# A change to a kernel

A Trainium2 kernel in raw Bass for eight cores. Each change is traced through the code before it is run; then its result is given, and at the end why.

## The inputs

From the reference program:

~~~python
D_MODEL = 1024
BATCH = 1
SEQ = 2048
DEPTH = 1
CHUNK = 64
HEAD_DIM = 64
N_HEADS_A = 8
KV_A = 2
GROUP_A = N_HEADS_A // KV_A
WINDOW = 128
WINDOW_CHUNKS = WINDOW // CHUNK
N_HEADS_B = 8
Q_BLOCK = 128
WIDTH_A = N_HEADS_A * HEAD_DIM
WIDTH_B = N_HEADS_B * HEAD_DIM
MIX_WIDTH = WIDTH_A + WIDTH_B
D_FF = ((8 * D_MODEL + 3 * 256 - 1) // (3 * 256)) * 256
SPLITS = (WIDTH_A, KV_A * HEAD_DIM, KV_A * HEAD_DIM, WIDTH_B, WIDTH_B, WIDTH_B, N_HEADS_B)
IN_COLS = sum(SPLITS)
EPS = 1e-6
ATTN_SCALE = HEAD_DIM ** -0.5
NEG_INF = -1e30
kernel_name = 'hybrid_swa_sink_fox_adaln_block'
_drawn_inputs = setup_inputs
def setup_inputs(seed: int = 0) -> dict:
    key = jax.random.key(seed)
    ks = jax.random.split(key, 16)
    nrm = jax.random.normal
    D = D_MODEL
    return {
        'x': nrm(ks[0], (BATCH, SEQ, D), jnp.float32),
        'c': nrm(ks[1], (BATCH, D), jnp.float32),
        'w_ada': nrm(ks[2], (DEPTH, D, 6 * D), jnp.float32) * D ** -0.5,
        'b_ada': 0.02 * nrm(ks[3], (DEPTH, 6 * D), jnp.float32),
        'g_norm_mix': 1.0 + 0.02 * nrm(ks[4], (DEPTH, D), jnp.float32),
        'w_in': nrm(ks[5], (DEPTH, D, IN_COLS), jnp.float32) * D ** -0.5,
        'b_forget': jax.random.uniform(ks[6], (DEPTH, N_HEADS_B), jnp.float32, 1.0, 4.0),
        'sinks': 0.5 * nrm(ks[7], (DEPTH, N_HEADS_A), jnp.float32),
        'g_grp_a': 1.0 + 0.02 * nrm(ks[8], (DEPTH, WIDTH_A), jnp.float32),
        'g_grp_b': 1.0 + 0.02 * nrm(ks[9], (DEPTH, WIDTH_B), jnp.float32),
        'w_out': nrm(ks[10], (DEPTH, MIX_WIDTH, D), jnp.float32) * MIX_WIDTH ** -0.5,
        'g_norm_ffn': 1.0 + 0.02 * nrm(ks[11], (DEPTH, D), jnp.float32),
        'w_gate_up': nrm(ks[12], (DEPTH, D, 2 * D_FF), jnp.float32) * D ** -0.5,
        'w_down': nrm(ks[13], (DEPTH, D_FF, D), jnp.float32) * D_FF ** -0.5,
        'g_final': 1.0 + 0.02 * nrm(ks[14], (D,), jnp.float32),
    }
def setup_inputs(seed=0):
    import zlib
    import numpy as np
    out = dict(_drawn_inputs(seed))
    spreads = {}
    factors = {'g_norm_mix': 4.794,
     'sinks': 8.0,
     'g_grp_a': 7.115,
     'g_grp_b': 7.728,
     'g_norm_ffn': 4.846,
     'g_final': 2.917}
    for name, (base, spread) in spreads.items():
        noise = np.random.default_rng([zlib.crc32(name.encode()), seed]).standard_normal(out[name].shape)
        drawn = base * np.exp(spread * noise) if base else spread * noise
        out[name] = __import__('jax').numpy.asarray(drawn.astype(out[name].dtype))
    for name, factor in factors.items():
        out[name] = (out[name] * factor).astype(out[name].dtype)
    return out
~~~

## The kernel

This version passes the check below. Parts that the changes do not touch are left out, as marked.

~~~python
from contextlib import ExitStack
import concourse.bass as bass
from concourse import mybir
from concourse.alu_op_type import AluOpType as ALU
F32 = mybir.dt.float32
F32R = mybir.dt.float32r
ACT = mybir.ActivationFunctionType
AXX = mybir.AxisListType.X
CORES = 8
P = 128
D = 1024
S = 2048
HD = 64
HA, KVA, HB = 8, 2, 8
# ... lines 15 to 17 left out
EPS = 1e-6
SCALE = HD ** -0.5
INV_SCALE = 8.0
NEG = -1e30
DT = D // P
# ... lines 23 to 29 left out
OWN = 2 * P
GROUP = 4 * P
HALF = 2 * P
NG = S // GROUP
NPAIR = HB // 2
# ... lines 35 to 37 left out
V_BADA, V_GMIX, V_GFFN, V_GGRP = 0, 16, 24, 32
V_ROWS = 40
RAW, MISC = 3, 3
# ... lines 41 to 48 left out
        self.ones = self.sbuf("ones", [P, P])
        self.eps = self.sbuf("eps", [P, 1])
        self.cols = self.sbuf("cols", [P, V_ROWS])
        self.mod = self.sbuf("mod", [P, 48])
        self.c_act = self.sbuf("c_act", [P, DT])
        self.a_mix = self.sbuf("a_mix", [P, DT])
# ... lines 55 to 71 left out
class Plan:
    TILES_V = 6
    def __init__(self):
# ... lines 75 to 81 left out
        tick = {job: n for n, job in enumerate(self.dense)}
        base = [tick["v", g, 0, 0] for g in range(NG)]
        self.base = base
        self.units = [("a", 0, j, s) for j in range(4) for s in range(2)]
        at = [tick["va", 1] + u for u in range(8)]
# ... lines 87 to 131 left out
        NT = max(max(c_at), len(self.dense) - 1) + 2
        extra = {n: [] for n in range(NT)}
        loads = {n: [] for n in range(NT)}
        place = 0
        for n in range(3, len(U)):
            place = max(place, self.w_free[n] + 1)
            extra[place].append(("w", n))
            if n + RAW < len(U):
                loads[place + 1].append(("raw", n + RAW))
# ... lines 141 to 155 stand in the diff
            for i in range(2):
                extra[hl + i].append(("hl", n, i))
            if n + 2 < self.NH:
                loads[hl + 3].append(("x", n + 2))
        self.slot_free = {3: tick["va", 2], 4: tick["q", 7]}
# ... lines 161 to 176 stand in the diff
        self.gates_at = {base[g] + 6: g for g in range(NG)}
        for g in range(NG):
            extra[base[g] + 4].append(("fd", g))
            loads[base[g] + 6].append(("nf", g))
        for u, (kind, g, p, s) in enumerate(self.units):
# ... lines 182 to 187 left out
        for v, first in enumerate((base[0] + 9, base[1] + 3, base[2] + 8, base[3] + 2)):
            for i in range(DT):
                n = v * DT + i
                extra[first + i].append(("lp", n))
                if n + MISC < NLATE:
                    loads[first + i + 1].append(("late_in", n + MISC))
            self.late_sum_at[first + DT] = v
# ... lines 195 to 201 stand in the diff
        out = []
        for k in range(NT):
            if 0 < k <= len(self.dense):
                out.append(("ev", k - 1))
# ... lines 206 to 220 left out
        self.items = out
        self.acc = ["tab", "scale", "shift", ("shift_end", 0), ("shift_end", 1)]
        for item in out:
# ... lines 224 to 237 left out
        self.A = {job: n for n, job in enumerate(self.acc)}
def stage_mix(k, d, y, gate_row, ahead, base):
    nc = k.nc
    plan = Plan()
    A, NU, units, dense = plan.A, plan.NU, plan.units, plan.dense
    NACC = 3
    NSLOT = 3
    N_ADA, ADA_RING = 2 * DT, 10
    top = [base]
    def at(name, shape, dt=F32, offset=None):
        size = 4
        for n in shape[1:]:
            size *= n
        if offset is None:
            offset = top[0]
            top[0] = -(-(offset + size) // 32) * 32
        return nc.alloc_sbuf_tensor_at(name, shape, dt, offset=offset)
    xs = [at(f"x_half{s}", [P, DT, HALF]) for s in range(2)]
# ... lines 256 to 261 stand in the diff
        h_lo.append(at(f"h_lo{s}", [P, DT, HALF], F32R))
    halo_hi = at("halo_hi", [P, DT, P], F32R, offset=h_at + 2 * DT * HALF * 4)
    halo_lo = at("halo_lo", [P, DT, P], F32R, offset=h_at + 2 * DT * HALF * 4 + DT * P * 4)
    q_b = at("q_b", [P, NPAIR, 2, OWN], F32R)
    acc0 = at("ada_sum", [P, 2 * D], offset=top[0])
    bias = [at(f"bias{s}", [P, 2, GROUP]) for s in range(3)]
# ... lines 268 to 289 left out
    lsoft = at("forget_soft", [P, HB, 4])
    before = at("forget_before", [P, HB, 4])
    total = at("forget_total", [P, HB])
    del8 = at("forget_step", [P, NG, HB])
# ... lines 294 to 300 stand in the diff
    with ExitStack() as st:
        acc = k.banks("p_acc", NACC, st)
        sc = k.banks("p_sc", 2, st)
# ... lines 304 to 310 stand in the diff
    ada_in, raw_in, x_in, st_in = k.sems("ada_in", ADA_RING), k.sems("raw_in", RAW), k.sems("x_in", 2), k.sems("st_in", MISC)
    bias_in, rr_in, late_in = k.sems("bias_in", 3), k.sems("rr_in", 2), k.sems("late_in", MISC)
    LAST_ST = plan.stats[-1][0] + 4
    a_view = d["w_ada"].rearrange("o (p t) n -> p (o t) n", t=DT)
    hi_jobs = [n for n, job in enumerate(plan.acc) if job[0] in ("q", "ka", "va", "v", "k")]
# ... lines 316 to 321 stand in the diff
            return halo_hi, halo_lo, w
        return h_hi[slot], h_lo[slot], w
    def rr_part(n):
        kind, g, w, slot = plan.halves[n]
# ... lines 326 to 350 left out
    def job_out(job, bank):
        if job[0] == "q":
            dst = q_a if job[1] < 4 else q_b
# ... lines 354 to 364 left out
        cols = slice(x * HALF, (x + 1) * HALF)
# ... lines 366 to 370 left out
    def readers_done(eng, job):
        if job[0] == "k" and (job[1] or job[2] >= 2):
            g, p = (job[1], job[2] - 2) if job[2] >= 2 else (job[1] - 1, job[2] + 2)
            eng.wait_ge(E["s_done"], max(u for u, unit in enumerate(units) if unit[0:3] == ("b", g, p)) + 1)
# ... lines 375 to 382 left out
    with nc.Block() as block:
        @block.sync
        def _(sp):
            def load_x(n):
                kind, g, w, _ = plan.halves[n]
                src = d["x_halo"] if kind == "halo" else d["x_half"][0 if kind == "own" else n - 1]
                if n >= 2:
                    if n - 2 < plan.FAST:
                        sp.wait_ge(E["lo_f"], (n - 1) * DT)
                    else:
                        sp.wait_ge(E["h_lo_slow"], 2 * slow_index(n - 2) + 2)
                sp.dma_start(xs[n % 2][:, :, 0:w], src.rearrange("p (t n) -> p t n", t=DT)).then_inc(x_in[n % 2], 16)
# ... lines 395 to 401 stand in the diff
                sp.dma_start(raw[n % RAW][:, 0:DT * unit_width(n)], raw_src(n)).then_inc(raw_in[n % RAW], 16)
            def load_ada(s):
                if s >= ADA_RING:
                    sp.wait_ge(E["ada_acc"], s - ADA_RING + 1)
# ... lines 406 to 420 stand in the diff
                    sp.wait_ge(E["scaled"], 4 * DT)
                elif g == 4:
                    sp.wait_ge(E["t1"], 2)
                src = d["rs_rows"][g, 0:n, :].rearrange("n p -> (n p)").partition_broadcast(P)
                sp.dma_start(rr[g % 2][:, 0:n * P], src).then_inc(rr_in[g % 2], 16)
            def load_late(n):
                v, t = divmod(n, DT)
                if n >= MISC:
                    sp.wait_ge(E["late_acc"], n - MISC + 1)
                col = plan.LATE[v] * D
                sp.dma_start(misc[n % MISC][:, :], a_view[:, t, col:col + D]).then_inc(late_in[n % MISC], 16)
            def load_bias(u):
# ... lines 433 to 435 left out
                if kind == "a":
                    src, dst = d["band"][s, j], bias[u % 3][:, :, 0:2 * P]
                else:
                    src, dst = d["nf_rows"][g, 2 * j:2 * j + 2, :].partition_broadcast(P), bias[u % 3][:, :, :]
# ... lines 440 to 487 stand in the diff
                elif item[0] == "rsave":
                    save_rstd(item[1])
                elif item[0] == "rload":
                    load_rstd(item[1])
# ... lines 492 to 504 left out
                elif item[0] == "late0" or item[0] == "late1" and item[1] < 3:
# ... lines 506 to 508 left out
                    sp.dma_start(late[0:1, :], d["b_ada"][:, col:col + D]).then_inc(E["late_in_row"], 16)
                    if v == 0:
                        sp.wait_ge(E["sq_done"], LAST_ST)
                        for n in range(MISC):
                            load_late(n)
            sp.wait_ge(E["h_lo_slow"], 2 * (plan.NH - plan.FAST))
            sp.dma_start(ahead.raw0[:, 0:KG * D].rearrange("p (t c) -> p t c", c=D),
# ... lines 516 to 522 stand in the diff
                nc.gpsimd.tensor_tensor(w_lo[:, slot, :, 0:w], raw_part(n), f32(w_hi[:, slot, :, 0:w]), ALU.subtract)\
                  .then_inc(E["w_lo"], 1)
            for n in range(3):
                low_w(n)
            for item in plan.items:
                if item[0] == "w":
                    low_w(item[1])
                elif item[0] == "t1":
# ... lines 531 to 537 stand in the diff
                    _, n, i = item
                    hh, hl, w = h_parts(n)
                    rows = slice(i * DT // 2, (i + 1) * DT // 2)
                    pool.wait_ge(E["h_hi_slow"], 2 * slow_index(n) + i + 1)
                    nc.gpsimd.tensor_tensor(hl[:, rows, :], xs[n % 2][:, rows, :], f32(hh[:, rows, :]), ALU.subtract)\
                      .then_inc(E["h_lo_slow"], 1)
                elif item[0] == "mk":
                    u = item[1]
                    pool.wait_ge(bias_in[u % 3], load_count(u, 3))
                    pool.wait_ge(E["mask_in"], 16 * (units[u][1] + 1))
                    nc.gpsimd.tensor_tensor(bias[u % 3][:, :, :], bias[u % 3][:, :, :],
                                            mask[:, :].unsqueeze(1).to_broadcast([P, 2, GROUP]), ALU.add).then_inc(E["masked"], 1)
                elif item[0] == "late0" or item[0] == "late1" and item[1] < 3:
# ... lines 551 to 553 left out
                    else:
                        last = ("l", v - 1, 0 if plan.LATE[v - 1] in (3, 4) else 1)
                        pool.wait_ge(E["job_free"], A[last] + 1)
                    nc.gpsimd.memset(late[:, :], 0.0).then_inc(E["late_cleared"], 1)
        @block.tensor
        def _(pe):
            def bank_of(n):
                if n >= NACC:
                    pe.wait_ge(E["job_free"], n - NACC + 1)
                return acc[n % NACC]
            def columns(n, w, count):
                bank = bank_of(n)
                for i in range(count):
                    last = nc.tensor.matmul(bank[:, i:i + 1], w[:, i * P:(i + 1) * P], k.ones[:, 0:1], start=True, stop=True)
# ... lines 568 to 579 stand in the diff
            columns(A["shift"], acc0[:, 0:D], DT)
            pe.wait_ge(ada_in[(N_ADA - 1) % ADA_RING], load_count(N_ADA - 1, ADA_RING))
            for part in range(2):
                bank = bank_of(A["shift_end", part])
# ... lines 584 to 586 left out
                last.then_inc(E["job_done"], 1)
# ... lines 588 to 593 left out
            def job(tick):
# ... lines 595 to 610 left out
                elif job[0] == "va":
# ... lines 612 to 614 left out
                    cols = slice(i * P, (i + 1) * P)
                    hh, hl = (own_hi[:, :, cols], own_lo[:, :, cols]) if i < 2 else (halo_hi[:, :, :], halo_lo[:, :, :])
# ... lines 617 to 619 left out
                elif job[0] == "v":
                    _, g, pn, b = job
                    hh, hl, n_half = group_half(g, b // 2)
# ... lines 623 to 626 left out
                    cols = slice(b % 2 * P, (b % 2 + 1) * P)
# ... lines 628 to 631 left out
                else:
                    _, g, p, x = job
                    hh, hl, n_half = group_half(g, x)
# ... lines 635 to 641 left out
            def scores(u):
# ... lines 643 to 645 left out
                cols = slice(s * P, (s + 1) * P)
                if kind == "a":
                    pe.wait_ge(E["job_free"], max(A["q", j], A["ka",]) + 1)
                    for i, (qp, kp) in enumerate(((0, 0), (0, 1), (1, 0))):
                        for hd in range(2):
                            rows = slice(hd * HD, (hd + 1) * HD)
                            keys = k_a[rows, kp, :].rearrange("p (b c) -> p b c", c=P)[:, s::2 - s, :]
                            last = nc.tensor.matmul(sc[hd][:, 0:2 * P], q_a[rows, j, qp, cols], keys, start=i == 0, stop=i == 2)
                else:
                    pe.wait_ge(E["job_free"], max(A["q", 4 + j], A["k", g, j, 1]) + 1)
                    for i, (qp, kp) in enumerate(((0, 0), (0, 1), (1, 0))):
                        for hd in range(2):
                            rows = slice(hd * HD, (hd + 1) * HD)
# ... lines 659 to 661 left out
            def transposes(q):
                u, hd = plan.pieces[q]
                if units[u][0] == "a":
                    pe.wait_ge(E["e_done"], 2 * u + 2)
                    src = [prob[u % 2][:, i // 2, i % 2 * P:(i % 2 + 1) * P] for i in range(4)]
                else:
                    pe.wait_ge(E["e_done"], 2 * u + hd + 1)
                    src = [prob[u % 2][:, hd, i * P:(i + 1) * P] for i in range(4)]
# ... lines 670 to 708 left out
                nc.tensor.matmul(bank[:, P:P + HB], k.ones[:, :], total[:, :], start=True, stop=True).then_inc(E["job_done"], 1)
# ... lines 710 to 718 left out
            for item in plan.items:
                if item[0] == "job":
                    job(item[1])
                elif item[0] == "rt":
                    rows_of_rstd(item[1], bank_of(A["rt", item[1]])).then_inc(E["job_done"], 1)
# ... lines 724 to 736 left out
        def _(act):
            def square(b):
                act.wait_ge(st_in[b % MISC], load_count(b, MISC))
                nc.scalar.activation(misc[b % MISC][:, :], misc[b % MISC][:, :], ACT.Square, accum_out=ss[:, b:b + 1])\
# ... lines 741 to 749 stand in the diff
                act.wait_ge(raw_in[n % RAW], load_count(n, RAW))
                if plan.w_free[n] is not None:
                    act.wait_ge(E["job_done"], A[dense[plan.w_free[n]]] + 1)
                nc.scalar.activation(w_hi[:, slot, :, 0:w], raw_part(n), ACT.Copy).then_inc(E["w_hi"], 1)
            def high_fast(n, rows=range(DT)):
                hh, _, w = h_parts(n)
                if n in plan.slot_free:
                    act.wait_ge(E["job_done"], A[dense[plan.slot_free[n]]] + 1)
                for t in rows:
                    act.wait_ge(E["scaled"], n * DT + t + 1)
                    if n == 0:
                        act.wait_ge(E["job_free"], A["shift_end", t // (DT // 2)] + 1)
                    nc.scalar.activation(hh[:, t, 0:w], xs[n % 2][:, t, 0:w], ACT.Identity, bias=k.mod[:, t:t + 1])\
                       .then_inc(E["hi_f"], 1)
            nc.scalar.preload_act_table_set("silu_and_others")
# ... lines 765 to 782 stand in the diff
                elif item[0] == "rs":
                    root(item[1])
# ... lines 785 to 791 stand in the diff
                    for t in range(2 * i, 2 * i + 2):
                        last = nc.scalar.activation(xs[n % 2][:, t, :], xs[n % 2][:, t, :], ACT.Identity, bias=k.mod[:, t:t + 1],
                                                    scale=k.a_mix[:, t:t + 1])
                    last.then_inc(E["h32"], 1)
                elif item[0] == "hl":
                    _, n, i = item
                    rows = slice(i * DT // 2, (i + 1) * DT // 2)
                    act.wait_ge(E["h32"], 4 * (slow_index(n) + 1))
                    act.wait_ge(E["job_done"], A[dense[plan.slot_free[n]]] + 1)
                    nc.scalar.activation(h_parts(n)[0][:, rows, :], xs[n % 2][:, rows, :], ACT.Copy).then_inc(E["h_hi_slow"], 1)
                elif item[0] == "ev":
                    n = A[dense[item[1]]]
                    src, hi, _ = job_out(dense[item[1]], acc[n % NACC])
                    readers_done(act, dense[item[1]])
                    act.wait_ge(E["job_done"], n + 1)
                    nc.scalar.activation(hi, src, ACT.Copy).then_inc(E["job_hi"], 1)
# ... lines 808 to 814 left out
                elif item[0] == "exp":
# ... lines 816 to 819 left out
                    for hd in range(2):
                        nc.scalar.activation(prob[u % 2][:, hd, 0:w], prob[u % 2][:, hd, 0:w], ACT.Exp, bias=negm[:, u, hd:hd + 1],
                                             scale=SCALE, accum_out=dn[:, u, hd:hd + 1]).then_inc(E["e_done"], 1)
# ... lines 823 to 825 left out
                elif item[0] == "fa":
# ... lines 827 to 831 left out
                    nc.scalar.activation(lsoft[:, :, :], lsoft[:, :, :], ACT.Exp, scale=-1.0).then_inc(E["f_act"], 1)
                    act.wait_ge(E["f_act"], 3 * g + 2)
                    nc.scalar.activation(lsoft[:, :, :], lsoft[:, :, :], ACT.Ln, bias=1.0).then_inc(E["f_act"], 1)
        @block.vector
        def _(dve):
            smalls = [0]
            def small(instr):
                smalls[0] += 1
                instr.then_inc(E["small"], 1)
            def after_small():
                dve.wait_ge(E["small"], smalls[0])
            def variance(g):
                c0, n = plan.stats[g]
                dve.wait_ge(E["sq_done"], c0 + n)
                nc.vector.tensor_scalar(var[:, c0:c0 + n], ss[:, c0:c0 + n], 1.0 / D, EPS, ALU.mult, ALU.add).then_inc(E["v_set"], 1)
# ... lines 847 to 853 stand in the diff
                after_small()
                small(nc.vector.tensor_scalar(rt[:, c], rt[:, c], -0.5, 1.5, ALU.mult, ALU.add))
                after_small()
                nc.vector.tensor_tensor(rstd[:, c], rstd[:, c], rt[:, c], ALU.mult).then_inc(E["rs_done"], 1)
            def scale_rows(n, ts):
                w = h_parts(n)[2]
# ... lines 860 to 866 stand in the diff
            def low(n, t):
                hh, hl, w = h_parts(n)
                dve.wait_ge(E["hi_f"], n * DT + t + 1)
                nc.vector.scalar_tensor_tensor(hl[:, t, 0:w], xs[n % 2][:, t, 0:w], k.mod[:, t:t + 1], f32(hh[:, t, 0:w]),
                                               ALU.add, ALU.subtract).then_inc(E["lo_f"], 1)
            def h_fast(n, ts=range(DT)):
                for t in ts:
                    scale_rows(n, range(t, t + 1))
                    if t >= ts.start + 2:
                        low(n, t - 2)
                low(n, ts.stop - 2)
                low(n, ts.stop - 1)
            nc.vector.memset(k.ones[:, :], 1.0).then_inc(E["ones_set"], 1)
# ... lines 880 to 888 stand in the diff
                dve.wait_ge(ada_in[s % ADA_RING], load_count(s, ADA_RING))
                if s % DT == 0:
                    nc.vector.tensor_scalar(acc0[:, cols], ada[s % ADA_RING][:, :], k.c_act[:, 0:1], None, ALU.mult)\
                      .then_inc(E["ada_acc"], 1)
                else:
                    dve.wait_ge(E["ada_acc"], s)
                    nc.vector.scalar_tensor_tensor(acc0[:, cols], ada[s % ADA_RING][:, :], k.c_act[:, s % DT:s % DT + 1], acc0[:, cols],
                                                   ALU.mult, ALU.add).then_inc(E["ada_acc"], 1)
# ... lines 897 to 921 stand in the diff
                dve.wait_ge(E["job_free"], A["shift"] + 1)
                nc.vector.tensor_tensor(k.mod[:, cols], acc[n % NACC][:, cols], k.mod[:, cols], ALU.add).then_inc(E["job_free"], 1)
                dve.wait_ge(E["job_free"], n + 1)
# ... lines 925 to 932 stand in the diff
            def logits(u):
                kind, g, j, s = units[u]
# ... lines 935 to 941 stand in the diff
                    dve.wait_ge(E["job_free"], A["g", g - 1] + 1)
                    small(nc.vector.tensor_tensor(mo[:, u, :], m_run[:, s, hc], del8[:, g - 1, hc], ALU.add))
                    old = mo[:, u, :]
# ... lines 945 to 949 left out
                else:
                    dve.wait_ge(bias_in[u % 3], load_count(u, 3))
                dve.wait_ge(E["s_done"], u + 1)
                for hd in range(2):
                    last = nc.vector.tensor_tensor_reduce(out=prob[u % 2][:, hd, 0:w], in0=sc[hd][:, 0:w], in1=bias[u % 3][:, hd, 0:w],
                                                          scale=1.0, scalar=INV_SCALE * NEG * 4, op0=ALU.add, op1=ALU.max,
# ... lines 956 to 1004 left out
                    nc.vector.tensor_copy(both, bank[:, 0:2 * HD]).then_inc(E["job_free"], 1)
# ... lines 1006 to 1025 left out
            def forget(g):
                dve.wait_ge(E["f_act"], 3 * (g + 1))
                if g:
                    dve.wait_ge(E["job_done"], A["g", g - 1] + 1)
# ... lines 1030 to 1034 left out
                nc.vector.tensor_tensor(total[:, :], before[:, :, 3], lg[:, :, 3], ALU.add).then_inc(E["g_ready"], 1)
            def forget_bias(g):
                n = A["g", g]
                bank = acc[n % NACC]
                dve.wait_ge(E["job_done"], n + 1)
                if g:
                    dve.wait_ge(E["nf_saved"], 16 * g)
                nc.vector.tensor_scalar(nf_sb[:, :], bank[0:HB * 4, 0:P], -INV_SCALE, None, ALU.mult).then_inc(E["nf_ready"], 1)
                nc.vector.tensor_scalar(del8[:, g, :], bank[:, P:P + HB], INV_SCALE, None, ALU.mult).then_inc(E["job_free"], 1)
            for item in plan.items:
                if item[0] == "rs":
# ... lines 1046 to 1052 stand in the diff
                    keep_rows(g, acc[A["rt", g] % NACC]).then_inc(E["job_free"], 1)
                elif item[0] == "ev":
                    job = dense[item[1]]
                    n = A[job]
                    src, hi, lo = job_out(job, acc[n % NACC])
                    dve.wait_ge(E["job_hi"], HI[n] + 1)
                    if job[0] == "v" and job[2] == 0:
                        if job[3] == 0 and job[1]:
                            dve.wait_ge(E["job_done"], A["g", job[1] - 1] + 1)
                        nc.vector.tensor_tensor(lg[:, :, job[3]], acc[n % NACC][:, 4 * HD:4 * HD + HB], b_f[:, :], ALU.add)\
                          .then_inc(E["logit_ready"], 1)
                    nc.vector.tensor_sub(lo, src, f32(hi)).then_inc(E["job_free"], 1)
# ... lines 1065 to 1095 left out
                        nc.vector.tensor_copy(k.mod[:, vec * DT:(vec + 1) * DT], acc[n % NACC][:, 0:DT]).then_inc(E["job_free"], 1)
# ... lines 1097 to 1107 left out
def stage_output(k, d, y, gate_row, ahead):
# ... lines 1109 to 1111 left out
    NT = OWN // P
    HW = D // 2
# ... lines 1114 to 1126 left out
    QT = 4
    with ExitStack() as st:
# ... lines 1129 to 1141 left out
        ssq, root, inv = (k.sbuf("o_" + n, [P, 2 * NT], F32, st) for n in ("ssq", "root", "inv"))
        bank = k.banks("o_bank", NBANK, st)
        tp = k.banks("o_tp", 2, st)
        h_tmp = [bank[2 * NT + s][:, :].rearrange("p (t q) -> p t q", q=P) for s in range(2)]
        x_in, g_in = k.sem("o_x_in"), k.sem("o_g_in")
# ... lines 1147 to 1161 left out
        def part(tensor, n):
            _, size, w = panel_in(n)
# ... lines 1164 to 1169 left out
        def low_share(n, share):
            w = panel_in(n)[2]
            cut = w * DVE_SHARE // 8
            cols = slice(cut, w) if share else slice(0, cut)
# ... lines 1174 to 1176 left out
        GROUPS = DT // QT
        TX, TA = NT * GROUPS, 2 * NT * GROUPS
# ... lines 1179 to 1181 left out
        with nc.Block() as block:
# ... lines 1183 to 1380 left out
            def _(dve):
# ... lines 1382 to 1396 left out
                def low_y(e):
                    i, rows, _ = group(e)
                    dve.wait_ge(S_["t_hi"], e + 1)
                    for q, t in enumerate(range(rows.start, rows.stop)):
                        cols = slice(i * P, (i + 1) * P)
# ... lines 1402 to 1410 left out
                def residual(i, gate, done, scaled, added):
                    for half in range(2):
                        n, cols = 2 * i + half, slice(half * HW, (half + 1) * HW)
# ... lines 1414 to 1417 left out
                def scaled_x(e):
                    _, rows, _ = group(e)
# ... lines 1420 to 1451 left out
                for j, (c, w) in enumerate(ffn):
# ... lines 1453 to 1458 left out
                    for i in range(NT):
# ... lines 1460 to 1462 left out
                        nc.vector.tensor_tensor(gated[j % 2][:, i, 0:w], bank[m % NBANK][:, 0:w], gated[j % 2][:, i, 0:w],
                                                ALU.mult).then_inc(S_["gated"], 1)
# ... lines 1465 to 1469 left out
                for i in range(NT):
                    residual(i, gate_row[1], S_["down"], S_["scaled"], S_["x2"])
                    dve.wait_ge(S_["f_root"], i + 1)
                    nc.vector.reciprocal(inv[:, i:i + 1], root[:, i:i + 1]).then_inc(S_["f_inv"], 1)
# ... lines 1474 to 1480 stand in the diff
        d[name] = nc.dram_tensor(name, shape, F32, kind="Internal").ap()
    with ExitStack() as stack:
        k = Core(nc, stack)
        y = k.sbuf("y", [P, 2, D], F32, stack)
        base = nc.sbuf_base
# ... lines 1486 to 1492 left out
def _core_constants(core):
    import numpy as np
    own = _own(core)
# ... lines 1496 to 1504 left out
        at = np.arange(2 * P)[None, :]
# ... lines 1506 to 1518 left out
def _panels(w):
    import numpy as np
    head = lambda at, h: np.arange(at + h * HD, at + (h + 1) * HD)
    cols = [np.concatenate([head(QA0, j), head(QA0, j + NPAIR)]) for j in range(NPAIR)]
# ... lines 1523 to 1526 left out
    first = np.concatenate([np.arange(VB0, VB0 + 2 * P), np.arange(FG0, FG0 + HB)])
    lay = lambda c: w[:, c].reshape(DT, P, len(c)).transpose(1, 0, 2).reshape(P, DT * len(c))
    return {"w_pan": np.stack([lay(c) for c in cols]), "w_v01": np.stack([lay(first[0:WU]), lay(first[WU:])])}
def kernel(**inputs):
    import numpy as np
    import concourse.bacc as bacc
# ... lines 1533 to 1539 stand in the diff
    shared.update(_panels(np.asarray(inputs["w_in"])[0]))
    lay = lambda rows: rows.T.reshape(DT, P, len(rows)).transpose(1, 0, 2).reshape(P, DT * len(rows))
    in_maps = []
# ... lines 1543 to 1549 stand in the diff
    nc = bacc.Bacc("TRN2", target_bir_lowering=False, num_devices=1)
    d = {n[3:]: nc.dram_tensor(n, a.shape, mybir.dt.from_np(a.dtype), kind="ExternalInput").ap()
         for n, a in in_maps[0].items()}
    d["out"] = nc.dram_tensor("out", (OWN, D), F32, kind="ExternalOutput").ap()
# ... lines 1554 to 1559 left out
~~~

## The check

Each version is built for the chip and then run in the instruction-level simulator with its race detector on. The run must end, and the outputs must be finite and agree with the reference within bounds. A version can fail by a data race, a semaphore race, a deadlock, NaN or inf, wrong values, a read of memory that it has not written, or a refusal by the build. The simulator fills memory that was never written with NaN and refuses most reads of bytes that still belong to an earlier tile.

## Change 1, to the kernel above

~~~diff
--- before.py
+++ after.py
@@ -141,15 +141,14 @@
         self.halves = [("own", 0, OWN, 2), ("halo", 0, P, 1)] + [("g", g, HALF, (2 * g + i) % 3) for g in range(NG) for i in range(2)]
         self.NH = len(self.halves)
         self.FAST = 4
-        for i in range(4):
-            extra[4 + i].append(("hf", 2, i))
-            extra[tick["va", 2] + 1 + i].append(("hf", 3, i))
-        own_free = tick["q", 7]
-        loads[tick["va", 2] + 1].append(("x", 4))
-        loads[own_free + 1].append(("x", 5))
-        for n, (t1, h32, hl) in {4: (own_free - 1, own_free, own_free + 4), 5: (base[0] + 5, base[0] + 6, base[0] + 15),
-                                 6: (base[0] + 8, base[0] + 10, base[1]), 7: (base[1] + 3, base[1] + 4, base[1] + 15),
-                                 8: (base[1] + 5, base[1] + 8, base[2]), 9: (base[2] + 2, base[2] + 3, base[2] + 15)}.items():
+        for i in range(2):
+            extra[9 + i].append(("hf", 2, i))
+            extra[11 + i].append(("hf", 3, i))
+        loads[11].append(("x", 4))
+        loads[13].append(("x", 5))
+        for n, (t1, h32, hl) in {4: (base[0] + 2, base[0] + 3, base[0] + 6), 5: (base[0] + 6, base[0] + 8, base[0] + 15),
+                                 6: (base[0] + 11, base[0] + 12, base[1]), 7: (base[1] + 5, base[1] + 6, base[1] + 15),
+                                 8: (base[1] + 8, base[1] + 10, base[2]), 9: (base[2] + 5, base[2] + 6, base[2] + 15)}.items():
             extra[t1].append(("t1", n))
             for i in range(4):
                 extra[h32 + i].append(("h32", n, i))
@@ -161,16 +160,15 @@
         for n in range(5, self.NH):
             hs = n - 2
             self.slot_free[n] = tick["k", (hs - 3) // 2, 3, (hs - 3) % 2]
-        self.stats = [(0, 3)] + [(3 + 4 * g, 4) for g in range(NG)]
-        for g, first in {2: 2, 3: 6, 4: base[0]}.items():
+        self.stats = [None] + [(4 * g, 4) for g in range(NG)]
+        for g, first in {1: 1, 2: 5, 3: 10, 4: base[0] + 2}.items():
             for i in range(4):
                 b = self.stats[g][0] + i
                 extra[first + i].append(("sq", b))
                 if b + MISC < self.stats[-1][0] + 4:
                     loads[first + i + 1].append(("st", b + MISC))
             extra[first + 4].append(("rs", g))
-        extra[0].append(("rs", 1))
-        self.rt_at = {2: 1, 8: 2, 12: 3, base[0] + 7: 4}
+        self.rt_at = {7: 1, 11: 2, base[0] + 4: 3, base[0] + 8: 4}
         for t, g in self.rt_at.items():
             loads[t].append(("rsave", g))
             loads[t + 1].append(("rload", g))
@@ -195,7 +193,7 @@
             extra[first + DT].append(("late1", v))
         for u in range(self.NU):
             kind, g = self.units[u][0:2]
-            when = at[u - 3] + 1 if u >= 3 else 0
+            when = at[u - 3] + 1 if u >= 3 else 4
             if kind == "b":
                 when = max(when, base[g] + 6)
             loads[when].append(("bias", u))
@@ -256,6 +254,9 @@
     rr = [at(f"rstd_rows{s}", [P, GROUP]) for s in range(2)]
     misc = [at(f"tokens{s}", [P, D]) for s in range(MISC)]
     h_at = top[0]
+    own_sq = at("own_squares", [P, DT, OWN], offset=h_at)
+    halo_sq = at("halo_squares", [P, DT, P], offset=h_at + DT * OWN * 4)
+    own_var, own_tmp = (at("own_" + n, [P, OWN + P], offset=h_at + s * (OWN + P) * 4) for s, n in enumerate(("var", "tmp")))
     h_hi, h_lo = [], []
     for s in range(3):
         h_hi.append(at(f"h_hi{s}", [P, DT, HALF], F32R))
@@ -294,7 +295,7 @@
     b_f = at("b_forget", [P, HB])
     sink8 = at("sink8", [P, NPAIR, 2])
     c_col = at("c_col", [P, DT])
-    ss, var, rstd, rt = (at("stat_" + n, [P, 20]) for n in ("sum", "var", "rstd", "tmp"))
+    ss, var, rstd, rt = (at("stat_" + n, [P, 16]) for n in ("sum", "var", "rstd", "tmp"))
     mx, mo, negm, diff, alpha, dn = (at("at_" + n, [P, NU, 2]) for n in ("max", "old", "neg", "diff", "alpha", "den"))
     m_run, den_run, dtmp, rden = (at("run_" + n, [P, 2, HB]) for n in ("max", "den", "tmp", "inv"))
     assert top[0] <= 229368, top[0]
@@ -304,7 +305,7 @@
         tp = k.banks("p_tp", 2, st)
         o = k.banks("p_o", 1, st)[0]
     one = lambda names: {n: k.sem(n) for n in names.split()}
-    E = one("c_in consts_in c_ready ones_set ada_acc mod_ready rt_done rs_ready "
+    E = one("c_in consts_in c_ready eps_set ones_set ada_acc mod_ready own_sq own_sum own_mean own_log own_root "
             "job_done job_hi job_free s_done l_done m_ready d_ready e_done alpha_ready t_done h_done lo_done p_done r_done "
             "w_hi w_lo small scaled hi_f lo_f t1 h32 h_hi_slow h_lo_slow sq_done v_set r_set rs_done ln_done rs_saved "
             "f_act logit_ready g_ready nf_ready nf_saved mask_in masked late_in_row late_cleared late_acc late_saved late_ready")
@@ -316,6 +317,7 @@
     HI = {n: i for i, n in enumerate(hi_jobs)}
     slow_index = lambda n: n - plan.FAST
     load_count = lambda n, ring: (n // ring + 1) * 16
+    rr_count = lambda g: (g + 1) // 2 * 16
     def h_parts(n):
         kind, g, w, slot = plan.halves[n]
         if kind == "halo":
@@ -395,7 +397,7 @@
             def load_st(b):
                 if b >= MISC:
                     sp.wait_ge(E["sq_done"], b - MISC + 1)
-                sp.dma_start(misc[b % MISC][:, :], d["x_tok"][b * P:(b + 1) * P, :]).then_inc(st_in[b % MISC], 16)
+                sp.dma_start(misc[b % MISC][:, :], d["x_tok"][OWN + b * P:OWN + (b + 1) * P, :]).then_inc(st_in[b % MISC], 16)
             def load_raw(n):
                 if n >= RAW:
                     sp.wait_ge(E["w_lo"], n - RAW + 1)
@@ -406,15 +408,12 @@
                 col = D if s < DT else 0
                 sp.dma_start(ada[s % ADA_RING][:, :], a_view[:, s % DT, col:col + D]).then_inc(ada_in[s % ADA_RING], 16)
             def save_rstd(g):
-                if g < 1:
-                    sp.wait_ge(E["rs_ready"], 1)
-                else:
-                    sp.wait_ge(E["job_free"], A["rt", g] + 1)
+                sp.wait_ge(E["job_free"], A["rt", g] + 1)
                 n = plan.stats[g][1]
                 sp.dma_start(d["rs_rows"][g, 0:n, :], rs_sb[0:n, :]).then_inc(E["rs_saved"], 16)
             def load_rstd(g):
                 n = plan.stats[g][1]
-                sp.wait_ge(E["rs_saved"], 16 * (g + 1))
+                sp.wait_ge(E["rs_saved"], 16 * g)
                 if g == 2:
                     sp.wait_ge(E["scaled"], 2 * DT)
                 elif g == 3:
@@ -440,48 +439,33 @@
                     sp.wait_ge(E["nf_saved"], 16 * (g + 1))
                 sp.dma_start(dst, src).then_inc(bias_in[u % 3], 16)
             consts = [(upto[:, :], d["upto"]), (halves[:, :], d["halves"]),
-                      (b_f[:, :], d["b_forget"].to_broadcast([P, HB])),
-                      (sink8[:, :, :].rearrange("p j h -> p (j h)"), d["sinks"].to_broadcast([P, HA]))]
+                      (b_f[:, :], d["forget_rows"]), (sink8[:, :, :].rearrange("p j h -> p (j h)"), d["sink_rows"])]
             sp.dma_start(c_col[:, :], d["c"].rearrange("o (p t) -> p (o t)", t=DT)).then_inc(E["c_in"], 16)
-            load_ada(0)
+            load_x(0)
+            load_x(1)
             sp.dma_start(table[:, :], d["vectors"]).then_inc(E["consts_in"], 16)
             sp.dma_start(k.ident[:, :], d["ident"]).then_inc(E["consts_in"], 16)
-            for s in range(1, 5):
+            for s in range(N_ADA - 2):
                 load_ada(s)
-            for b in range(3):
+            load_raw(0)
+            load_ada(N_ADA - 2)
+            load_raw(1)
+            load_ada(N_ADA - 1)
+            load_raw(2)
+            for b in range(2):
                 load_st(b)
-            for s in range(5, 11):
-                load_ada(s)
-            load_x(0)
-            load_ada(11)
-            load_raw(0)
-            load_ada(12)
-            load_ada(13)
-            load_raw(1)
-            save_rstd(0)
-            load_ada(14)
-            load_rstd(0)
-            load_ada(15)
-            load_raw(2)
-            load_x(1)
+            load_raw(3)
+            load_st(2)
             for dst, src in consts:
                 sp.dma_start(dst, src).then_inc(E["consts_in"], 16)
-            load_st(3)
-            load_st(4)
-            load_raw(3)
-            load_st(5)
             load_raw(4)
             load_x(2)
-            load_st(6)
             load_raw(5)
-            load_st(7)
-            load_st(8)
             load_x(3)
-            load_st(9)
             for item in plan.items:
                 if item[0] == "x" and item[1] >= 4:
                     load_x(item[1])
-                elif item[0] == "st" and item[1] >= 10:
+                elif item[0] == "st":
                     load_st(item[1])
                 elif item[0] == "raw" and item[1] >= 6:
                     load_raw(item[1])
@@ -516,7 +500,7 @@
                          d["w_out"].rearrange("o (t p) n -> p (o t) n", p=P)[:, 0:KG, :]).then_inc(ahead.raw_in, 16)
         @block.gpsimd
         def _(pool):
-            nc.gpsimd.memset(k.eps[:, :], EPS)
+            nc.gpsimd.memset(k.eps[:, :], EPS).then_inc(E["eps_set"], 1)
             def low_w(n):
                 slot, w = plan.wunits[n][1], unit_width(n)
                 pool.wait_ge(E["w_hi"], n + 1)
@@ -531,7 +515,7 @@
                     n = item[1]
                     rows, g = rr_part(n)
                     pool.wait_ge(x_in[n % 2], load_count(n, 2))
-                    pool.wait_ge(rr_in[g % 2], load_count(g, 2))
+                    pool.wait_ge(rr_in[g % 2], rr_count(g))
                     nc.gpsimd.tensor_tensor(xs[n % 2][:, :, :], xs[n % 2][:, :, :],
                                             rows.unsqueeze(1).to_broadcast([P, DT, HALF]), ALU.mult).then_inc(E["t1"], 1)
                 elif item[0] == "hl":
@@ -568,12 +552,12 @@
                 last.then_inc(E["job_done"], 1)
             def rows_of_rstd(g, bank):
                 c0, n = plan.stats[g]
-                pe.wait_ge(E["rs_done"], g + 1)
+                pe.wait_ge(E["rs_done"], g)
                 return nc.tensor.transpose(bank[0:n, 0:P], rstd[:, c0:c0 + n], k.ident[:, :])
             pe.wait_ge(E["consts_in"], 16 * 2)
             nc.tensor.transpose(acc[0][:, 0:V_ROWS], table[:, :], k.ident[0:V_ROWS, 0:V_ROWS]).then_inc(E["job_done"], 1)
-            pe.wait_ge(E["rs_done"], 1)
-            rows_of_rstd(0, tp[0]).then_inc(E["rt_done"], 1)
+            pe.wait_ge(E["own_sum"], 2)
+            nc.tensor.matmul(tp[0][:, 0:OWN + P], k.ones[:, :], rr[1][:, 0:OWN + P], start=True, stop=True).then_inc(E["own_mean"], 1)
             pe.wait_ge(E["ada_acc"], DT)
             columns(A["scale"], acc0[:, D:2 * D], DT)
             pe.wait_ge(E["ada_acc"], N_ADA - 1)
@@ -741,9 +725,9 @@
                    .then_inc(E["sq_done"], 1)
             def root(g):
                 c0, n = plan.stats[g]
-                act.wait_ge(E["v_set"], g + 1)
+                act.wait_ge(E["v_set"], g)
                 nc.scalar.activation(rt[:, c0:c0 + n], var[:, c0:c0 + n], ACT.Ln).then_inc(E["ln_done"], 1)
-                act.wait_ge(E["ln_done"], g + 1)
+                act.wait_ge(E["ln_done"], g)
                 nc.scalar.activation(rstd[:, c0:c0 + n], rt[:, c0:c0 + n], ACT.Exp, scale=-0.5).then_inc(E["r_set"], 1)
             def high_w(n):
                 slot, w = plan.wunits[n][1], unit_width(n)
@@ -765,18 +749,20 @@
             act.wait_ge(E["c_in"], 16)
             nc.scalar.activation(k.c_act[:, :], c_col[:, :], ACT.Silu).then_inc(E["c_ready"], 1)
             nc.scalar.preload_act_table_set("natural_log_exp_and_others")
-            for b in range(3):
-                square(b)
-            root(0)
+            for n, (dst, w) in enumerate(((own_sq, OWN), (halo_sq, P))):
+                act.wait_ge(x_in[n], 16)
+                nc.scalar.activation(dst[:, :, :], xs[n][:, :, 0:w], ACT.Square).then_inc(E["own_sq"], 1)
+            act.wait_ge(E["own_mean"], 1)
+            act.wait_ge(E["eps_set"], 1)
+            nc.scalar.activation(rr[0][:, 0:OWN + P], tp[0][:, 0:OWN + P], ACT.Ln, bias=k.eps[:, 0:1], scale=1.0 / D)\
+               .then_inc(E["own_log"], 1)
+            act.wait_ge(E["own_log"], 1)
+            nc.scalar.activation(rr[0][:, 0:OWN + P], rr[0][:, 0:OWN + P], ACT.Exp, scale=-0.5).then_inc(E["own_root"], 1)
             high_w(0)
             high_w(1)
+            high_fast(0)
             high_w(2)
-            high_fast(0)
-            square(3)
-            square(4)
             high_fast(1)
-            square(5)
-            square(6)
             for item in plan.items:
                 if item[0] == "sq":
                     square(item[1])
@@ -785,7 +771,7 @@
                 elif item[0] == "w":
                     high_w(item[1])
                 elif item[0] == "hf":
-                    high_fast(item[1], range(2 * item[2], 2 * item[2] + 2))
+                    high_fast(item[1], range(4 * item[2], 4 * item[2] + 4))
                 elif item[0] == "h32":
                     _, n, i = item
                     act.wait_ge(E["t1"], slow_index(n) + 1)
@@ -847,7 +833,7 @@
             def newton(g):
                 c0, n = plan.stats[g]
                 c = slice(c0, c0 + n)
-                dve.wait_ge(E["r_set"], g + 1)
+                dve.wait_ge(E["r_set"], g)
                 small(nc.vector.tensor_tensor(rt[:, c], rstd[:, c], rstd[:, c], ALU.mult))
                 after_small()
                 small(nc.vector.tensor_tensor(rt[:, c], rt[:, c], var[:, c], ALU.mult))
@@ -860,7 +846,8 @@
                 rows, g = rr_part(n)
                 x = xs[n % 2]
                 dve.wait_ge(x_in[n % 2], load_count(n, 2))
-                dve.wait_ge(rr_in[g % 2], load_count(g, 2))
+                if g:
+                    dve.wait_ge(rr_in[g % 2], rr_count(g))
                 for t in ts:
                     nc.vector.scalar_tensor_tensor(x[:, t, 0:w], x[:, t, 0:w], k.a_mix[:, t:t + 1], rows, ALU.mult, ALU.mult)\
                       .then_inc(E["scaled"], 1)
@@ -880,9 +867,32 @@
             small(nc.vector.memset(before[:, :, 0], 0.0))
             def keep_rows(g, bank):
                 n = plan.stats[g][1]
-                if g:
-                    dve.wait_ge(E["rs_saved"], 16 * g)
+                if g > 1:
+                    dve.wait_ge(E["rs_saved"], 16 * (g - 1))
                 return nc.vector.tensor_copy(rs_sb[0:n, :], bank[0:n, 0:P])
+            def own_rstd():
+                cols = slice(0, OWN + P)
+                mean, v, t, r = tp[0][:, cols], own_var[:, :], own_tmp[:, :], rr[0][:, cols]
+                dve.wait_ge(E["own_sum"], 2)
+                dve.wait_ge(E["own_root"], 1)
+                small(nc.vector.tensor_scalar(v, mean, 1.0 / D, EPS, ALU.mult, ALU.add))
+                small(nc.vector.tensor_tensor(t, r, r, ALU.mult))
+                after_small()
+                small(nc.vector.tensor_tensor(t, t, v, ALU.mult))
+                after_small()
+                small(nc.vector.tensor_scalar(t, t, -0.5, 1.5, ALU.mult, ALU.add))
+                after_small()
+                small(nc.vector.tensor_tensor(r, r, t, ALU.mult))
+            def scale_vector():
+                dve.wait_ge(E["job_free"], 1)
+                dve.wait_ge(E["job_done"], A["scale"] + 1)
+                nc.vector.tensor_tensor(k.mod[:, DT:2 * DT], acc[A["scale"] % NACC][:, 0:DT],
+                                        k.cols[:, V_BADA + DT:V_BADA + 2 * DT], ALU.add).then_inc(E["job_free"], 1)
+                dve.wait_ge(E["job_free"], A["scale"] + 1)
+                nc.vector.scalar_tensor_tensor(k.a_mix[:, :], k.mod[:, DT:2 * DT], 1.0, k.cols[:, V_GMIX:V_GMIX + DT],
+                                               ALU.add, ALU.mult).then_inc(E["mod_ready"], 1)
+                dve.wait_ge(E["mod_ready"], 1)
+                after_small()
             dve.wait_ge(E["c_ready"], 1)
             for s in range(N_ADA - 1):
                 cols = slice(D, 2 * D) if s < DT else slice(0, D)
@@ -897,25 +907,19 @@
                 if s == 1:
                     dve.wait_ge(E["job_done"], 1)
                     nc.vector.tensor_copy(k.cols[:, :], acc[0][:, 0:V_ROWS]).then_inc(E["job_free"], 1)
+                elif s == 2:
+                    for n, (src, cols) in enumerate(((own_sq, slice(0, OWN)), (halo_sq, slice(OWN, OWN + P)))):
+                        dve.wait_ge(E["own_sq"], n + 1)
+                        nc.vector.reduce_sum(rr[1][:, cols], src[:, :, :].rearrange("p t q -> p q t"), AXX).then_inc(E["own_sum"], 1)
                 elif s == 5:
-                    variance(0)
-                elif s == 6:
-                    newton(0)
-                elif s == 7:
-                    dve.wait_ge(E["rt_done"], 1)
-                    keep_rows(0, tp[0]).then_inc(E["rs_ready"], 1)
-            dve.wait_ge(E["job_free"], 1)
-            b_cols = k.cols[:, V_BADA:V_BADA + 2 * DT]
-            dve.wait_ge(E["job_done"], A["scale"] + 1)
-            nc.vector.tensor_tensor(k.mod[:, DT:2 * DT], acc[A["scale"] % NACC][:, 0:DT], b_cols[:, DT:2 * DT], ALU.add)\
+                    own_rstd()
+                elif s == DT + 2:
+                    scale_vector()
+                elif s > DT + 2:
+                    scale_rows(0, range(2 * (s - DT - 3), 2 * (s - DT - 2)))
+            dve.wait_ge(E["job_done"], A["shift"] + 1)
+            nc.vector.tensor_tensor(k.mod[:, 0:DT], acc[A["shift"] % NACC][:, 0:DT], k.cols[:, V_BADA:V_BADA + DT], ALU.add)\
               .then_inc(E["job_free"], 1)
-            dve.wait_ge(E["job_free"], A["scale"] + 1)
-            nc.vector.scalar_tensor_tensor(k.a_mix[:, :], k.mod[:, DT:2 * DT], 1.0, k.cols[:, V_GMIX:V_GMIX + DT], ALU.add, ALU.mult)\
-              .then_inc(E["mod_ready"], 1)
-            dve.wait_ge(E["mod_ready"], 1)
-            dve.wait_ge(E["job_done"], A["shift"] + 1)
-            nc.vector.tensor_tensor(k.mod[:, 0:DT], acc[A["shift"] % NACC][:, 0:DT], b_cols[:, 0:DT], ALU.add).then_inc(E["job_free"], 1)
-            scale_rows(0, range(DT))
             for part in range(2):
                 n, cols = A["shift_end", part], slice(part * DT // 2, (part + 1) * DT // 2)
                 dve.wait_ge(E["job_done"], n + 1)
@@ -925,8 +929,6 @@
                 for t in range(cols.start, cols.stop):
                     low(0, t)
             h_fast(1)
-            dve.wait_ge(E["consts_in"], 16 * 6)
-            small(nc.vector.tensor_scalar(sink8[:, :, :], sink8[:, :, :], INV_SCALE, None, ALU.mult))
             def head_cols(u):
                 kind, g, j, s = units[u]
                 return slice(2 * j, 2 * j + 2)
@@ -935,7 +937,12 @@
                 w = 2 * P if kind == "a" else GROUP
                 hc = head_cols(u)
                 old = None
+                if u == 0:
+                    dve.wait_ge(E["consts_in"], 16 * 6)
+                    small(nc.vector.tensor_scalar(sink8[:, :, :], sink8[:, :, :], INV_SCALE, None, ALU.mult))
                 if kind == "a":
+                    if u == 0:
+                        after_small()
                     old = sink8[:, j, :]
                 elif g:
                     after_small()
@@ -1046,7 +1053,7 @@
                     variance(item[1])
                     newton(item[1])
                 elif item[0] == "hf":
-                    h_fast(item[1], range(2 * item[2], 2 * item[2] + 2))
+                    h_fast(item[1], range(4 * item[2], 4 * item[2] + 4))
                 elif item[0] == "rt":
                     g = item[1]
                     dve.wait_ge(E["job_done"], A["rt", g] + 1)
@@ -1474,7 +1481,7 @@
                     dve.wait_ge(S_["f_inv"], i + 1)
                     nc.vector.scalar_tensor_tensor(xn[:, i, :], x1[:, i, :], inv[:, i:i + 1], g_fin[:, :], ALU.mult, ALU.mult)\
                       .then_inc(S_["out"], 1)
-_WEIGHTS = ["c", "w_ada", "b_ada", "b_forget", "w_out", "w_gate_up", "w_down", "g_final"]
+_WEIGHTS = ["c", "w_ada", "b_ada", "w_out", "w_gate_up", "w_down", "g_final"]
 def build(nc, d):
     d = dict(d)
     for name, shape in (("rs_rows", (5, 4, P)), ("nf_rows", (NG, HB, GROUP))):
@@ -1533,7 +1540,9 @@
     from concourse.bass_utils import run_bass_kernel_spmd as run
     x = np.asarray(inputs["x"])[0].reshape(NB, P, D)
     shared = {n: np.ascontiguousarray(inputs[n]) for n in _WEIGHTS}
-    shared["sinks"] = np.ascontiguousarray(np.asarray(inputs["sinks"]).reshape(1, 2, NPAIR).transpose(0, 2, 1).reshape(1, HA))
+    every = lambda row: np.broadcast_to(row.reshape(1, -1), (P, row.size))
+    shared["sink_rows"] = every(np.asarray(inputs["sinks"]).reshape(2, NPAIR).T)
+    shared["forget_rows"] = every(np.asarray(inputs["b_forget"]))
     shared["vectors"] = np.concatenate([np.asarray(inputs[n]).reshape(-1)[:2 * D].reshape(-1, P) for n in
                                         ("b_ada", "g_norm_mix", "g_norm_ffn", "g_grp_a", "g_grp_b")])
     shared.update(_constants())
@@ -1543,7 +1552,7 @@
     for core in range(CORES):
         own = _own(core)
         halo = np.concatenate([x[b - 1, CHUNK:] if b else np.zeros((CHUNK, D), x.dtype) for b in own])
-        rows = np.concatenate([x[own].reshape(OWN, D), halo, x.reshape(S, D)])
+        rows = np.concatenate([x[own].reshape(OWN, D), x.reshape(S, D)])
         x_half = np.stack([lay(x[own].reshape(OWN, D))] + [lay(part) for part in x.reshape(S // HALF, HALF, D)])
         arrays = dict(shared, x_tok=rows, x_half=x_half, x_halo=np.ascontiguousarray(lay(halo)), **_core_constants(core))
         in_maps.append({"in_" + n: np.ascontiguousarray(a) for n, a in arrays.items()})
~~~

### Trace

1. The hunks in order.
 - Plan: `hf` jobs become 2 chunks of 4 at ticks 9-12; `x` 4/5 load at 11/13; new t1/h32/hl ticks.
 - Plan: `stats` loses the own/halo entry and becomes 16 blocks; `sq`, `rs` and `rt_at` move; bias 0-2 load at tick 4.
 - SBUF: `own_sq`, `halo_sq`, `own_var`, `own_tmp` overlay the h ring; the stat tiles shrink from 20 to 16 columns.
 - Semaphores: `rt_done` and `rs_ready` go; `eps_set` and five `own_*` come; `rr_count` replaces `load_count` for `rr_in`.
 - SP: offset in `load_st`, `save_rstd`/`load_rstd` thresholds, prefix order, constants from `forget_rows`/`sink_rows`.
 - Pool: eps increments. PE: ones-matmul into `tp[0]`, 384 columns. ACT: squares, Ln, Exp on `rr[0]`.
 - DVE: `reduce_sum` to `rr[1]`, `own_rstd`, `scale_vector`, early `scale_rows(0)`, sink scaling in `logits(0)`.
 - Host: broadcast rows; `x_tok` without the halo.

2. Overlay bytes. A half tile is 8·256·4 = 8192 bytes. `own_sq` covers h_at+0..8191, which is `h_hi[0]`. `halo_sq` covers 8192..12287, inside `h_lo[0]`. The halo tiles start at 16384 and own (slot 2) at 32768. `own_var` is 0..1535 and `own_tmp` 1536..3071, over `own_sq`. Does `own_var` destroy squares still being read? `own_rstd` begins with `dve.wait_ge(E["own_sum"], 2)`, so both reductions are complete.

3. The first later writer of slot 0 is half 2, which has no `slot_free` entry. Its ACT write waits `scaled` ≥ 17, sent by DVE after `own_rstd`. The last small of `own_rstd` reads `own_tmp`; `after_small()` in `scale_vector` waits for it before any `scaled`. `h_lo[0]` is written by DVE after it waited `own_sum`. Ordered. Whether the hidden `ada` tiles share this region is in left-out lines.

4. New reads in order. ACT: `act.wait_ge(x_in[n], 16)`, Square into the overlay, `own_sq`. DVE at s=2 waits `own_sq` 1 then 2 and reduces over t into `rr[1]` columns 0:256 and 256:384. PE waits `own_sum` 2; K=128, N=384, fp32: 1536 bytes, within a 2 KiB bank. The ones-stationary gives every partition the sum over t and p, thus all 1024 features. `k.ones` is set by the DVE memset at the head of the queue; the Trainium skill states DVE is strict FIFO, and `own_sum` comes many DVE instructions and waits later.

5. PSUM collision on `tp[0]`? PE writes, then `own_mean`; ACT Ln reads, `own_log`, Exp, `own_root`; DVE reads `mean` only after `own_root` ≥ 1. The Trainium skill says two engines in one bank and quadrant collide even on reads; here they take turns. The next PE writers of `tp`, the transposes, wait `e_done`, which lies behind DVE's logits, hence behind the waited smalls.

6. Ln bias: `k.eps` is written by Pool with `eps_set`, and ACT waits for it. The bias is [P,1] and the scale 1/D, so Exp(-0.5·Ln) is the reciprocal root. DVE refines r·(1.5−0.5·r²·v); each dependent pair has `after_small()`. `v` and `r*r` are independent. The last write to `rr[0]` is waited in `scale_vector`. The values agree with an rstd.

7. Is there a cycle in the prefix? SP issues c, x0, x1, table and ident without waits, then ada 0..13 (ada 13 needs `ada_acc` ≥ 4). DVE s=1 needs the table transpose; s=2 needs the squares; s=5 needs `own_root`, behind PE's matmul and `eps_set`. PE then waits `ada_acc` 8, reached at s=7. s=10 needs job_done 2, the scale columns: available. s=11,12,13,14 scale rows 0-1, 2-3, 4-5, 6-7: all eight. `range(N_ADA - 1)` ends at s=14. No instruction waits backwards.

8. `job_free` order: tab 1, scale 2, shift 3, shift_end 4 and 5. `scale_vector` waits 1 before reading `k.cols`, and 2 before `a_mix`. Scaling x[0] in place follows ACT's squares through `own_sq` 1, and x[1] through 2. Both reads ended before s=5.

9. ACT: `high_w(0)`, `high_w(1)`, `high_fast(0)`, `high_w(2)`, `high_fast(1)`. Raw 0 to 2 are issued with ada 14 and 15, before any wait on `w_lo`. SP's `load_raw(3)` needs w_lo 1, raw 4 w_lo 2, x2 lo_f 8, raw 5 w_lo 3, x3 lo_f 16; all come from the prefix of DVE, ACT and Pool.

10. Could the four later constants satisfy PE's `consts_in` ≥ 32 early? They are issued after `load_raw(3)`, which needs `w_lo`, hence `high_w(0)`, hence `own_mean`, sent after PE passed that wait. The 96 wait covers all six. `logits(0)` holds it, then the small and `after_small()` before `old = sink8`. `b_f` is first read at a `v` evacuation, later on the same queue, if unit 0 precedes base[0], as `at` starts at `tick["va", 1]`.

11. `rr_count`: g=1 → 16 on ring 1, g=2 → 16 on ring 0, g=3 → 32, g=4 → 32. Loads 1 and 3 go to `rr[1]`, 2 and 4 to `rr[0]`: matches. Reuse of `rr[1]` by load 1: it waits rs_saved 16, behind DVE's rt copy, behind `own_root`, behind PE's read. Load 2 waits scaled 16, load 3 scaled 32, load 4 t1 2: each the last reader. `keep_rows` waits 16·(g−1) for g>1: right with saves starting at 1.

12. Stats: blocks 0-3 squared at ticks 1-4, rs 5, rt 7, save 7, load 8, hf(2) 9-10. Token loads: st 3 at tick 2 waits sq_done 1; st 8 at tick 7 waits 6, done at tick 6; st 15 waits 13. `LAST_ST` = 16. The `x_tok` offset OWN with rows own+2048 is right; 16 columns fit 12+4.

13. Half 4's x load at tick 11 waits lo_f 24, finished by hf(2) at tick 10; x5 at 13 waits 32, from hf(3) at 11-12. hf(3) also waits `va` 2; its tick is in left-out lines, though even a PE job at that tick needs only earlier evacuations and weight splits (`w_lo`). t1 4 at base0+2 needs rr 2, loaded at tick 12. x6 at base0+9 waits h_lo_slow 2 from Pool at base0+7; t1 6 is at base0+11 and rr 3 at base0+5. Load 4 at base0+9 waits t1 5 at base0+6. The last, x9, loads at hl(7)+3 = base1+18, before t1 9 at base2+5 if a group is 16 jobs.

14. Half 4's last h32 shares tick base0+6 with its first hl. Would ACT wait `h32` ≥ 4 ahead of issuing the fourth? The h32 loop appends before the hl loop for the same n, so the list order is right; the emitting lines are left out. Half 5 and later have a gap.

15. Host rows: sinks (2,4) transposed to (4,2) give the old order; `forget_rows` is [128,8]. `_WEIGHTS` drops `b_forget`, whose only printed reader was changed.

16. No printed line fails. The riskiest new access is the overlay in slot 0, closed by `after_small()` before the first `scaled`; the hidden placement of ada and the item order are the remaining uncertainty. The forecast is a pass.

Verdict before the run: it passes the check (chance of passing: 80 in 100).

### Result

The version passed the check. It also gave the right result on a Trainium2 chip.

## Why change 1 passed

A near version deadlocked:

~~~text
DeadlockException: Deadlock detected!
simulate(): machine quiescent with 8 timeline(s) still parked — deadlock:
  Core 0: DVE waits for PL, PL waits for SP, SP waits for DVE.
  Core 0: DVE is stuck at I-5357 (EventSemaphore, just before kernel.py:961): masked (Sem149) is 0 and must be >= 1. PL I-532 (TensorTensor, kernel.py:532) would add 1, but comes 4 instructions after I-526, where PL is stuck; 15 more instructions would add to it.
  Core 0: PL is stuck at I-526 (EventSemaphore, just before kernel.py:519): x_in0 (Sem168) is 48 and must be >= 64. SP I-298 (DMACopy, kernel.py:396) would add 16, but comes 3 instructions after I-293, where SP is stuck; 1 more instruction would add to it.
[cut]
~~~

From that version to this one:

~~~diff
--- before.py
+++ after.py
@@ -147,7 +147,7 @@
         loads[11].append(("x", 4))
         loads[13].append(("x", 5))
-        for n, (t1, h32, hl) in {4: (base[0] + 3, base[0] + 5, base[0] + 9), 5: (base[0] + 6, base[0] + 9, base[0] + 15),
-                                 6: (base[0] + 8, base[0] + 10, base[1]), 7: (base[1] + 3, base[1] + 4, base[1] + 15),
-                                 8: (base[1] + 5, base[1] + 8, base[2]), 9: (base[2] + 2, base[2] + 3, base[2] + 15)}.items():
+        for n, (t1, h32, hl) in {4: (base[0] + 2, base[0] + 3, base[0] + 6), 5: (base[0] + 6, base[0] + 8, base[0] + 15),
+                                 6: (base[0] + 11, base[0] + 12, base[1]), 7: (base[1] + 5, base[1] + 6, base[1] + 15),
+                                 8: (base[1] + 8, base[1] + 10, base[2]), 9: (base[2] + 5, base[2] + 6, base[2] + 15)}.items():
             extra[t1].append(("t1", n))
             for i in range(4):
~~~

The place most likely to break is the order of half 6's load against its first Pool use, because every engine follows the same tick plan in order.

`loads[hl + 3].append(("x", n + 2))` places x 6 at hl(4)+3. In the near version hl(4) is base[0]+9, so x 6 loads at base[0]+12, while `("t1", 6)` stands at base[0]+8. Pool then waits for data that SP issues four ticks later.

The message agrees. `x_in0` is 48 (halves 0, 2 and 4) and must be 64, which is `load_count(6, 2)`. The missing add is the DMACopy behind SP's stuck point. Pool cannot reach the TensorTensor that raises `masked`, DVE waits for `masked`, and SP waits for DVE. Which SP wait on DVE that is, the printed part of the message does not show.

This version has hl(4) at base[0]+6, so x 6 loads at base[0]+9, two ticks before t1 at base[0]+11. With 16 jobs per group, the loads of x 7, 8 and 9 fall at base[1]+2, base[1]+3 and base[2]+2, ahead of t1 at base[1]+5, base[1]+8 and base[2]+5.

The rule comes from the code and the message: an in-order engine stuck on a wait issues nothing behind it.

The trace in hindsight. Step 13 decided it: "x6 at base0+9 waits h_lo_slow 2" and "t1 6 is at base0+11" are the two places the near version had reversed. It checked x 4, 5, 6 and 9 but not x 7 and 8, whose margins are 3 and 5 ticks.



Step 13 assumed 16 jobs per group and a hidden `va` tick; step 14 leaned on left-out emission order; step 10 on where unit 0 falls; step 3 left the `ada` placement open. The pass shows that the orders these steps needed held in the simulator; it does not confirm each assumption by itself. The chip gave the right result in the run reported.

To carry over. When a tick plan is retimed, compute for each ring buffer the tick of its reload (here `hl + 3`) and of its first use. The reload must come first, or an in-order engine can block the very work that SP waits for.
